# A change to a kernel

A Trainium2 kernel in Tile for eight cores. Each change is traced through the code before it is run; then its result is given, and at the end why.

## The inputs

From the reference program:

~~~python
D_MODEL = 2048
BATCH = 1
SEQ = 512
DEPTH = 1
MIX_WIDTH = D_MODEL
HG_DK = 128
HG_DV = 128
HG_HEADS = (MIX_WIDTH // 2) // HG_DV
HG_K = HG_HEADS * HG_DK
HG_V = HG_HEADS * HG_DV
GDN_DK = 128
GDN_DV = 128
GDN_HEADS = (MIX_WIDTH - HG_V) // GDN_DV
GDN_K = GDN_HEADS * GDN_DK
GDN_V = GDN_HEADS * GDN_DV
CONV_W = 4
CHUNK = 64
D_FF = 4 * D_MODEL
N_DIR = 2
EPS = 1e-6
IN_SPLITS = (HG_K, HG_K, HG_K, HG_V, HG_V,
             GDN_K, GDN_K, GDN_V, GDN_V,
             N_DIR * GDN_HEADS, N_DIR * GDN_HEADS)
IN_COLS = sum(IN_SPLITS)
kernel_name = "hymba_style_hgrn2_gated_deltanet_encoder_layer"
_first_inputs = setup_float32
_narrow_inputs = setup_float32
~~~

The reference program's inputs, by name, type and shape, before any split over the cores:

~~~text
x: bfloat16 [1, 512, 2048]
norm1_w: bfloat16 [1, 2048]
w_in: bfloat16 [1, 2048, 9248]
hg_lb_logits_fwd: bfloat16 [2, 1024]
hg_lb_logits_bwd: bfloat16 [2, 1024]
hg_norm_w: bfloat16 [1, 128]
gdn_conv_w: bfloat16 [1, 4, 3072]
gdn_a_log: bfloat16 [1, 2, 8]
gdn_dt_bias: bfloat16 [1, 2, 8]
gdn_norm_w: bfloat16 [1, 128]
w_out: bfloat16 [1, 2048, 2048]
norm2_w: bfloat16 [1, 2048]
w_mlp_in: bfloat16 [1, 2048, 8192]
w_mlp_out: bfloat16 [1, 8192, 2048]
final_norm_w: bfloat16 [2048]
~~~

## The kernel

This version passes the check below. Parts that the changes do not touch are left out, as marked.

~~~python
from contextlib import ExitStack
import numpy as np
import ml_dtypes
import concourse.bass as bass
import concourse.tile as tile
from concourse import mybir
ALL8 = ("core_a", "core_b", "hbm")
GROUPS = [list(range(8))]
BF = mybir.dt.bfloat16
F32 = mybir.dt.float32
U8 = mybir.dt.uint8
ACT = mybir.ActivationFunctionType
ALU = mybir.AluOpType
P, T, D, KT = 128, 512, 2048, 16
EPS = 1e-6
S_HQ, S_HFF, S_HFB, S_HI, S_HG, S_GQ, S_GK, S_GV, S_GZ = range(9)
def input_shard_spec():
    return {
        "hg_lb_logits_fwd": (None, ALL8),
        "hg_lb_logits_bwd": (None, ALL8),
        "gdn_a_log": (None, None, ALL8),
        "gdn_dt_bias": (None, None, ALL8),
        "x": (None, ("core_a", "core_b"), None),
        "norm1_w": (None, "hbm"),
        "norm2_w": (None, ALL8),
        "w_out": (None, None, ALL8),
        "w_mlp_in": (None, None, ALL8),
        "w_mlp_out": (None, None, ALL8),
        "final_norm_w": (ALL8,),
    }
def _const_bf():
    return np.eye(P).astype(ml_dtypes.bfloat16)
def _const_u8():
    r = np.arange(P)
    parts = []
    for l in range(7):
        sz = 1 << l
        cols = np.arange(P).reshape(-1, 2, sz)
        for kind in range(2):
            c = cols[:, 0 if kind == 0 else 1, :].reshape(-1)
            want = 1 if kind == 0 else 0
            m = ((r[:, None] // (2 * sz)) == (c[None, :] // (2 * sz))) & (((r[:, None] // sz) % 2) == want)
            parts.append(m)
    s, t = r[:, None], r[None, :]
    parts.append(s <= t)
    parts.append(s >= t)
    return np.concatenate(parts, 1).astype(np.uint8)
def kernel(tc, ins, outs):
    nc = tc.nc
    out = outs[0]
    V, S, G, PE = nc.vector, nc.scalar, nc.gpsimd, nc.tensor
    cbf_np, cu_np = _const_bf(), _const_u8()
    cbf_d = nc.inline_tensor(cbf_np, name="cbf_tab")
    cu_d = nc.inline_tensor(cu_np, name="cu_tab")
    pid_v = nc.vector.partition_id()
    with ExitStack() as top:
        wp = top.enter_context(tc.sbuf_pool(name="wp", bufs=1))
        cp = top.enter_context(tc.sbuf_pool(name="cp", bufs=1))
        pp = top.enter_context(tc.psum_pool(name="pp", bufs=1))
        ph1 = ExitStack()
        winp = top.enter_context(tc.sbuf_pool(name="winp", bufs=1))
        cq = ph1.enter_context(tc.sbuf_pool(name="cq", bufs=1))
        xst = ExitStack()
        xp = xst.enter_context(tc.sbuf_pool(name="xp", bufs=1))
        NB = {"s": 3, "h": 2, "a": 1}
        def psg(name, shape=(P, 512), dt=F32, tag="s"):
            return pp.tile(list(shape), dt, name=name, tag=tag, bufs=NB[tag])
        def psm(name, shape=(P, 512), dt=F32):
            return pp.tile(list(shape), dt, name=name, tag="mm", bufs=2)
        x = ins["x"]
        rows = cq.tile([64, P], BF, name="rows")
        cbf = cp.tile([P, cbf_np.shape[1]], BF, name="cbf")
        G.dma_start(out=cbf[:], in_=cbf_d[:, :])
        S.dma_start(out=rows[0:8, :], in_=ins["norm1_w"][0, :].rearrange("(a b) -> a b", b=P))
        S.preload_act_table_set("natural_log_exp_and_others")
        xq = winp.tile([P, 2, 1024], BF, name="xq", tag="whg")
        for f in range(2):
            nc.sync.dma_start(out=xq[:, f, :], in_=x[0, :, f * 1024:f * 1024 + 1024])
        pid = nc.sync.partition_id()
        ident = cbf[:, 0:128]
        w_in = ins["w_in"]
        wst = {}
        EV = KT * 256 + 32
        pair = {}
        def load_into(t_, si):
            wst[si] = t_
            nc.sync.dma_start(out=t_, in_=w_in[0, :, bass.ds(pid * P + si * 1024, P)].rearrange("(k p) c -> p k c", p=P))
        def load_stream(si):
            n_ = len(wst)
            if n_ % 2 == 0:
                pair[0] = winp.tile([P, EV], BF, name=f"wpair{n_ // 2}", tag=f"pair{n_ // 2}")
            load_into(pair[0][:, (n_ % 2) * 2048:(n_ % 2) * 2048 + 2048].rearrange("p (k c) -> p k c", c=P), si)
        load_stream(S_GK)
        wba = winp.tile([P, KT, 32], BF, name="wba", tag="wba")
        scal = cq.tile([P, 4], BF, name="scal")
        rows2 = cq.tile([32, P], BF, name="rows2")
        for s_ in (1, 0, 2):
            nc.sync.dma_start(out=rows2[4 * s_:4 + 4 * s_, :], in_=ins["gdn_conv_w"][0, :, bass.ds(pid * P + s_ * 1024, P)])
        nc.sync.dma_start(out=wba[:], in_=w_in[0, :, 9216:9248].rearrange("(k p) c -> p k c", p=P))
        nc.sync.dma_start(out=scal[:, 0:2], in_=ins["gdn_a_log"][0].rearrange("d h -> h d").partition_broadcast(P))
        nc.sync.dma_start(out=scal[:, 2:4], in_=ins["gdn_dt_bias"][0].rearrange("d h -> h d").partition_broadcast(P))
        cu = cq.tile([P, cu_np.shape[1]], U8, name="cu")
        nc.sync.dma_start(out=cu[:], in_=cu_d[:, :])
        G.dma_start(out=rows2[12:14, :], in_=ins["norm2_w"][0, :].rearrange("(a b) -> a b", b=P))
        G.dma_start(out=rows2[14:15, :], in_=ins["hg_norm_w"][:, :])
        G.dma_start(out=rows2[15:16, :], in_=ins["gdn_norm_w"][:, :])
        G.dma_start(out=rows2[16:18, :], in_=ins["hg_lb_logits_fwd"][:, :])
        G.dma_start(out=rows2[18:20, :], in_=ins["hg_lb_logits_bwd"][:, :])
        mk = cq.tile([P, 3, 2, P], BF, name="mk")
        tri, ntri, neg = [[mk[:, a, d, :] for d in range(2)] for a in range(3)]
        epsc = cp.tile([P, 2], F32, name="epsc")
        V.memset(epsc[:, 0:1], EPS)
        V.memset(epsc[:, 1:2], 128 * EPS)
        ones1 = cq.tile([P, P], BF, name="ones1")
        V.memset(ones1[:], 1.0)
        ones128 = cq.tile([P, P], BF, name="ones128")
        V.memset(ones128[:], 128.0)
        onesm = cp.tile([P, P], BF, name="onesm")
        V.memset(onesm[:], 1.0 / 128)
        zer = cq.tile([P, P], BF, name="zer")
        V.memset(zer[:], 0.0)
        rsF = cq.tile([P, T], BF, name="rsF")
        V.memset(rsF[:], 1.0)
        V.memset(rsF[:].rearrange("p (n c) -> p n c", c=128)[:, :, 0:1], 0.0)
        rsB = cq.tile([P, T], BF, name="rsB")
        V.memset(rsB[:], 1.0)
        V.memset(rsB[:].rearrange("p (n c) -> p n c", c=128)[:, :, 127:128], 0.0)
        def zero_bank(ap_):
            PE.matmul(ap_, zer[:], zer[:].unsqueeze(1).broadcast_to([P, 4, P]), start=True, stop=False, skip_group_check=True)
        hts = [winp.tile([P, 4, 2, 4, P], BF, name=f"ht{a}", tag=f"ht{a}") for a in range(2)]
        KA = [f * 8 + 2 * b + j for b in range(4) for j in range(2) for f in range(2)]
        KO = KA[::-1]
        def hk(kt):
            return hts[(kt % 8) // 4][:, :, kt // 8, kt % 4, :]
        xown8 = cp.tile([P, 8, 256], BF, name="xown8")
        cum = cq.tile([P, 14, 4, 64], U8, name="cum")
        ss1 = cp.tile([P, 4], F32, name="ss1")
        rstd1 = cp.tile([P, 1], F32, name="rstd1")
        junk = xp.tile([P, 1024], BF, name="junk")
        junk2 = xp.tile([P, 1024], BF, name="junk2")
        xs = xp.tile([P, 1024], BF, name="xs")
        vhg = winp.tile([P, 4, P], BF, name="vhg")
        bg = winp.tile([P, 4, 4], F32, name="bg")
        hs = [xp.tile([P, 2, P], BF, name=f"hs{b}") for b in range(4)]
        bgp = psg("bgp", (P, 4, 32), tag="h")
        def bg_mm(a):
            for tt in range(4):
                for kt in KA[4 * a:4 * a + 4]:
                    PE.matmul(bgp[:, tt, :], hk(kt)[:, tt, :], wba[:, kt, :], start=a + tt == 0 and kt == KA[0], stop=kt == KA[-1], skip_group_check=True)
        ET_ = mybir.EngineType
        with tc.collective(replica_groups=GROUPS, shared_outs=[hts[0][:], hts[1][:], xown8[:]], sems=5) as cc, \
                tc.manual_schedule(engines={ET_.PE, ET_.DVE, ET_.Activation, ET_.SP}):
            for q_ in range(2):
                sl = slice(q_ * 512, q_ * 512 + 512)
                S.activation(junk[:, sl], xq[:, q_, 0:512], ACT.Square, accum_out=ss1[:, q_:q_ + 1])
                V.scalar_tensor_tensor(out=junk2[:, sl], in0=xq[:, q_, 512:1024], scalar=1.0, in1=xq[:, q_, 512:1024],
                                       op0=ALU.mult, op1=ALU.mult, accum_out=ss1[:, 2 + q_:3 + q_])
            V.tensor_tensor(out=ss1[:, 0:1], in0=ss1[:, 0:1], in1=ss1[:, 2:3], op=ALU.add)
            V.scalar_tensor_tensor(out=ss1[:, 0:1], in0=ss1[:, 1:2], scalar=ss1[:, 0:1], in1=ss1[:, 3:4], op0=ALU.add, op1=ALU.add)
            rps = psg("rps", (P, 64), BF, "a")
            PE.transpose(rps[:, 0:8], rows[0:8, :], ident[0:8, 0:8])
            n1T = cq.tile([P, 8], F32, name="n1T")
            V.tensor_copy(n1T[:], rps[:, 0:8])
            S.activation(rstd1[:], ss1[:, 0:1], ACT.Ln, scale=1.0 / D, bias=epsc[:, 0:1])
            S.activation(rstd1[:], rstd1[:], ACT.Exp, scale=-0.5)
            for a in range(2):
                V.tensor_scalar(xs[:, 512 * a:512 * a + 512], xq[:].rearrange("p f c -> p (f c)")[:, bass.ds((pid_v % 2) * 1024 + 512 * a, 512)], rstd1[:, 0:1], None, op0=ALU.mult)
            for a in range(2):
                pst = psg(f"xT{a}", (P, 4, P), BF, "s")
                for j in range(4):
                    PE.transpose(pst[:, j], xs[:, (a * 4 + j) * P:(a * 4 + j + 1) * P], ident)
                for b in (2 * a, 2 * a + 1):
                    V.tensor_tensor(out=hs[b][:], in0=pst[:, 2 * b - 4 * a:2 * b - 4 * a + 2], in1=n1T[:, 2 * b:2 * b + 2].unsqueeze(2).broadcast_to([P, 2, P]), op=ALU.mult)
                    dst = hts[a][:, :, :, 2 * b - 4 * a:2 * b - 4 * a + 2, :].rearrange("p t f j c -> p (t f) j c")
                    inc = cc.remote_dma_broadcast_einops(dst, hs[b][:], remote_sem=cc.sems[b], repeat="R p j c -> S p R j c")
                    cc.wait_inc(cc.sems[b], inc, acquire=[dst])
            V.memset(pair[0][:, 2048:2049], 0.0)
            wps = psg("warm", tag="h")
            for i in range(5):
                PE.matmul(wps[:], ident, rsF[:], start=True, stop=True)
            x_sent = cc.last_trigger.ins
            with tc.issue_after(x_sent):
                cum_i = G.tensor_copy(cum[:], cu[:, 0:896].rearrange("p (a b) -> p a b", b=64).unsqueeze(2).broadcast_to([P, 14, 4, 64]))
            with tc.issue_after(cum_i.ins):
                inc = cc.remote_dma_broadcast_einops(xown8[:], xq[:].rearrange("p f c -> p (f c)"), remote_sem=cc.sems[4], rearrange="R p (S c) -> S p R c")
                cc.wait_inc(cc.sems[4], inc, acquire=[xown8[:]])
            xown = xown8[:, 0::2, :]
            if True:
                load_stream(S_HFF)
                load_stream(S_GQ)
                load_stream(S_GV)
                load_stream(S_HFB)
                load_stream(S_HI)
                load_stream(S_HQ)
                load_stream(S_GZ)
                load_into(winp.tile([P, KT, P], BF, name="whg", tag="whg")[:], S_HG)
                wo = wp.tile([P, KT, 256], BF, name="wo")
                nc.sync.dma_start(out=wo[:], in_=ins["w_out"][0].rearrange("(k p) c -> p k c", p=P))
                w1 = wp.tile([P, KT, 1024], BF, name="w1", tag="w1")
                for h in range(4):
                    nc.sync.dma_start(out=w1[:, 4 * h:4 * h + 4, :], in_=ins["w_mlp_in"][0, 512 * h:512 * h + 512, :].rearrange("(k p) c -> p k c", p=P))
                fnw = cp.tile([P, 256], BF, name="fnw")
                nc.sync.dma_start(out=fnw[:], in_=ins["final_norm_w"][0:256].partition_broadcast(P))
        xst.close()
        sp = ph1.enter_context(tc.sbuf_pool(name="sp", bufs=1, reuse_waits="tile"))
        rp2 = psg("rp2", (P, 64), BF, "a")
        PE.transpose(rp2[:, 0:20], rows2[0:20, :], ident[0:20, 0:20])
        cols = cp.tile([P, 20], F32, name="cols")
        V.tensor_copy(cols[:], rp2[:, 0:20])
        n2T = cols[:, 12:14]
        hgn, gdnn = cols[:, 14:15], cols[:, 15:16]
        CL = -40.0
        def tmp(name, tag, bufs):
            return sp.tile([P, T], F32, name=name, tag=tag, bufs=bufs)
        def proj(si, name, tag, bufs):
            ps = psm(name)
            for kt in KO:
                PE.matmul(ps[:], wst[si][:, kt, :], hk(kt), start=kt == KO[0], stop=kt == KO[-1])
            u = tmp(name + "_u", tag, bufs)
            with tc.high_priority(2000):
                V.tensor_scalar(u[:], ps[:], CL, None, op0=ALU.max)
            return u
        dg = cq.tile([P, 12, P], BF, name="dg")
        for i in (4, 5, 6, 7, 0, 1, 2, 3, 8, 9, 10, 11):
            V.tensor_scalar(dg[:, i, :], ident, cols[:, i:i + 1], None, op0=ALU.mult)
        def stream(si, name):
            ps = psm(name)
            ko = KA if si == S_GK else KO
            for kt in ko:
                PE.matmul(ps[:], wst[si][:, kt, :], hk(kt), start=kt == ko[0], stop=kt == ko[-1])
            u = sp.tile([P, T + 3], BF, name=name + "_pad", tag="upad", bufs=2)
            G.memset(u[:, 0:2], 0.0)
            G.memset(u[:, T + 2:T + 3], 0.0)
            with tc.high_priority(2000):
                S.copy(u[:, 2:T + 2], ps[:])
            return u
        def conv(u, name, cidx):
            pc = psg(name + "_c", tag="h" if cidx == 0 else "a")
            for j in range(4):
                PE.matmul(pc[:], dg[:, cidx * 4 + j, :], u[:, j:j + T], start=j == 0, stop=j == 3)
            return pc
        def conv_stream(si, name, cidx, outdt, pc=None):
            if pc is None:
                pc = conv(stream(si, name), name, cidx)
            uc, e = (tcb[:, 2, :], tcb[:, 3, :]) if cidx == 0 else (tcb[:, 0, :], tcb[:, 1, :])
            o = uc if outdt == F32 else sp.tile([P, T], outdt, name=name + "_s")[:]
            with tc.high_priority(400):
                V.tensor_scalar(uc, pc[:], CL, None, op0=ALU.max)
                S.activation(e, uc, ACT.Exp, scale=-1.0)
                S.activation(e, e, ACT.Ln, bias=1.0)
                S.activation(e, e, ACT.Exp, scale=-1.0)
                V.tensor_tensor(out=o, in0=uc, in1=e, op=ALU.mult)
            return o, e
        def l2n(oe, name, ones, eps):
            o, rn = oe
            sq = sp.tile([P, T], BF, name=name + "_sq", tag="sq", bufs=2)
            S.activation(sq[:], o, ACT.Square)
            pn = psg(name + "_n", tag="h")
            PE.matmul(pn[:], ones[:], sq[:], start=True, stop=True)
            S.activation(rn, pn[:], ACT.Ln, bias=eps)
            S.activation(rn, rn, ACT.Exp, scale=-0.5)
            r = sp.tile([P, T], BF, name=name + "_nb")
            V.tensor_tensor(out=r[:], in0=o, in1=rn, op=ALU.mult)
            return r
        for d in range(2):
            V.tensor_copy(tri[d], cu[:, 896 + d * P:1024 + d * P])
            V.tensor_scalar(ntri[d], tri[d], -1.0, 1.0, op0=ALU.mult, op1=ALU.add)
            V.tensor_scalar(neg[d], ntri[d], -1e9, None, op0=ALU.mult)
        gk_u = sp.tile([P, T + 3], BF, name="gk_pad", tag="upad", bufs=2)
        G.memset(gk_u[:, 0:2], 0.0)
        G.memset(gk_u[:, T + 2:T + 3], 0.0)
        gkp = psm("gk")
        gk_c = psg("gk_c", tag="a")
        with tc.manual_schedule(engines={ET_.PE, ET_.Activation, ET_.DVE}):
            for a in range(4):
                for kt in KA[4 * a:4 * a + 4]:
                    PE.matmul(gkp[:], wst[S_GK][:, kt, :], hk(kt), start=kt == KA[0], stop=kt == KA[-1])
                if a == 3:
                    S.copy(gk_u[:, 2:260], gkp[:, 0:258])
                    V.tensor_copy(gk_u[:, 260:T + 2], gkp[:, 258:T])
                bg_mm(a)
            V.tensor_copy(bg[:].unsqueeze(3), bgp[:].rearrange("p t (a h) -> p t a h", h=8)[:, :, :, bass.ds(pid_v, 1)])
            for h in range(2):
                for j in range(4):
                    PE.matmul(gk_c[:, h * 256:h * 256 + 256], dg[:, 4 + j, :], gk_u[:, h * 256 + j:h * 256 + j + 256], start=j == 0, stop=j == 3)
        tcb = winp.tile([P, 4, T], F32, name="tcb", tag="tcb")
        gk_uc, gk_e = tcb[:, 0, :], tcb[:, 1, :]
        kn_sq = sp.tile([P, T], BF, name="kn_sq", tag="sq", bufs=2)
        kn = sp.tile([P, T], BF, name="kn_nb")
        kn_n = psg("kn_n", tag="a")
        for h in range(2):
            sl = slice(h * 256, h * 256 + 256)
            u_, e_ = gk_uc[:, sl], gk_e[:, sl]
            V.tensor_scalar(u_, gk_c[:, sl], CL, None, op0=ALU.max)
            S.activation(e_, u_, ACT.Exp, scale=-1.0)
            S.activation(e_, e_, ACT.Ln, bias=1.0)
            S.activation(e_, e_, ACT.Exp, scale=-1.0)
            V.tensor_tensor(out=u_, in0=u_, in1=e_, op=ALU.mult)
            S.activation(kn_sq[:, sl], u_, ACT.Square)
            PE.matmul(kn_n[:, sl], ones1[:], kn_sq[:, sl], start=True, stop=True)
            S.activation(e_, kn_n[:, sl], ACT.Ln, bias=epsc[:, 0:1])
            S.activation(e_, e_, ACT.Exp, scale=-0.5)
            V.tensor_tensor(out=kn[:, sl], in0=u_, in1=e_, op=ALU.mult)
        beta = sp.tile([P, 4, 2], F32, name="beta")
        V.tensor_scalar(beta[:], bg[:, :, 0:2], CL, None, op0=ALU.max)
        S.activation(beta[:], beta[:], ACT.Exp, scale=-1.0)
        S.activation(beta[:], beta[:], ACT.Ln, bias=1.0)
        S.activation(beta[:], beta[:], ACT.Exp, scale=-1.0)
        nbeta = sp.tile([P, 4, 2], F32, name="nbeta")
        V.tensor_scalar(nbeta[:], beta[:], -1.0, None, op0=ALU.mult)
        za = sp.tile([P, 4, 2], F32, name="za")
        V.tensor_tensor(out=za[:], in0=bg[:, :, 2:4], in1=scal[:, 2:4].unsqueeze(1).broadcast_to([P, 4, 2]), op=ALU.add)
        ab = sp.tile([P, 4, 2], F32, name="ab")
        V.scalar_tensor_tensor(out=ab[:], in0=za[:], scalar=-1.0, in1=za[:], op0=ALU.mult, op1=ALU.max)
        S.activation(ab[:], ab[:], ACT.Exp, scale=-1.0)
        S.activation(ab[:], ab[:], ACT.Ln, bias=1.0)
        sfp = sp.tile([P, 4, 2], F32, name="sfp")
        V.scalar_tensor_tensor(out=sfp[:], in0=za[:], scalar=0.0, in1=ab[:], op0=ALU.max, op1=ALU.add)
        ea = sp.tile([P, 2], F32, name="ea")
        S.activation(ea[:], scal[:, 0:2], ACT.Exp)
        g = sp.tile([P, 2, 4], F32, name="g")
        V.scalar_tensor_tensor(out=g[:].rearrange("p d c -> p c d"), in0=sfp[:], scalar=-1.0,
                               in1=ea[:].unsqueeze(1).broadcast_to([P, 4, 2]), op0=ALU.mult, op1=ALU.mult)
        g3 = sp.tile([P, 2, 8], BF, name="g3")
        gr = sp.tile([P, 2, 8], F32, name="gr")
        gv = g[:].rearrange("p d c -> p (d c)")
        V.tensor_copy(g3[:, 0, :], gv)
        V.tensor_tensor(out=gr[:, 0, :], in0=gv, in1=g3[:, 0, :], op=ALU.subtract)
        V.tensor_copy(g3[:, 1, :], gr[:, 0, :])
        pcg = psg("pcg", (P, 2, 3, 4))
        for d in range(2):
            for i_, lh in enumerate((tri[d], ntri[d], ones1[:])):
                for k_ in range(2):
                    PE.matmul(pcg[:, d, i_, :], lh, g3[:, k_, d * 4:d * 4 + 4], start=k_ == 0, stop=k_ == 1)
        ngc = sp.tile([P, 2, 4], F32, name="ngc")
        V.tensor_scalar(ngc[:], pcg[:, :, 0, :], -1.0, None, op0=ALU.mult)
        ec = sp.tile([P, 2, 3, 4], F32, name="ec")
        S.activation(ec[:], pcg[:], ACT.Exp)
        egB, ET = [], []
        for d in range(2):
            pb = psg(f"gcB{d}", (P, 4, P))
            for c in range(4):
                for k_ in range(2):
                    PE.matmul(pb[:, c, :], g3[:, k_, d * 4 + c:d * 4 + c + 1].broadcast_to([P, P]), tri[d], start=c + k_ == 0, stop=False, skip_group_check=True)
            e_ = sp.tile([P, T], BF, name=f"egB{d}")
            S.activation(e_[:], pb[:].rearrange("p c t -> p (c t)"), ACT.Exp)
            egB.append(e_)
            for c in range(4):
                PE.matmul(pb[:, c, :], ident, neg[d], start=False, stop=True, skip_group_check=True)
            et = sp.tile([P, 4, P], BF, name=f"ET{d}")
            for c in range(4):
                S.activation(et[:, c, :], pb[:, c, :], ACT.Exp, bias=ngc[:, d, c:c + 1])
            ET.append(et)
        xn2T = cp.tile([P, 2, 4, P], BF, name="xn2T")
        idf2 = cp.tile([P, P], F32, name="idf2")
        G.tensor_copy(idf2[:], ident)
        pG = psg("pG", (P, 4, P))
        for c in range(4):
            PE.matmul(pG[:, c, :], kn[:, c * P:(c + 1) * P], kn[:, c * P:(c + 1) * P], start=True, stop=True)
        nat = []
        for d in range(2):
            n_ = sp.tile([P, 4, P], BF, name=f"nat{d}")
            for c in range(4):
                V.scalar_tensor_tensor(out=n_[:, c, :], in0=pG[:, c, :], scalar=nbeta[:, c, d:d + 1], in1=ET[d][:, c, :], op0=ALU.mult, op1=ALU.mult)
            nat.append(n_)
        pk = psg("pk", (P, 4, P), BF, "a")
        for c in range(4):
            PE.transpose(pk[:, c, :], kn[:, c * P:(c + 1) * P], ident)
        kT = sp.tile([P, 4, P], BF, name="kT")
        S.copy(kT[:], pk[:])
        kd, kst = [], []
        for d in range(2):
            a_ = sp.tile([P, 4, P], BF, name=f"kd{d}")
            G.tensor_tensor(out=a_[:], in0=kT[:], in1=ec[:, d, 0, :].unsqueeze(2).broadcast_to([P, 4, P]), op=ALU.mult)
            b_ = sp.tile([P, 4, P], BF, name=f"kst{d}")
            G.tensor_tensor(out=b_[:], in0=kT[:], in1=ec[:, d, 1, :].unsqueeze(2).broadcast_to([P, 4, P]), op=ALU.mult)
            kd.append(a_)
            kst.append(b_)
        X, Z, Y = [], [], []
        with tc.issue_after(x_sent):
            for d in range(2):
                x_ = sp.tile([P, 4, P], BF, name=f"X{d}")
                z_ = sp.tile([P, 4, P], BF, name=f"Z{d}")
                y_ = sp.tile([P, 4, P], BF, name=f"Y{d}")
                G.tensor_copy(x_[:], ident.unsqueeze(1).broadcast_to([P, 4, P]))
                G.tensor_copy(z_[:], ident.unsqueeze(1).broadcast_to([P, 4, P]))
                G.memset(y_[:], 0.0)
                X.append(x_)
                Z.append(z_)
                Y.append(y_)
        def colsel(t_, l, par):
            sz = 1 << l
            return t_[:].rearrange("p c (j b s) -> p (c j) b s", b=2, s=sz)[:, :, par, :]
        def lmask(l, kind):
            m = cu[:, (l * 2 + kind) * 64:(l * 2 + kind) * 64 + 64]
            return m
        def mview(ap_, l):
            return ap_.rearrange("p c (j s) -> p (c j) s", s=1 << l)
        def halfc(t_, l, par):
            return t_.rearrange("p (j b s) -> p j b s", b=2, s=1 << l)[:, :, par, :]
        for d in range(2):
            py = psg(f"py0{d}", (P, 4, P))
            for c in range(4):
                PE.matmul(py[:, c, :], nat[d][:, c, :], ident, start=True, stop=True)
            V.copy_predicated(colsel(X[d], 0, d), mview(cum[:, d], 0), colsel(py, 0, d))
            V.copy_predicated(colsel(Z[d], 0, 1 - d), mview(cum[:, 1 - d], 0), colsel(nat[d], 0, 1 - d))
        for l in range(1, 7):
            pys = []
            for d in range(2):
                py = psg(f"py{l}{d}", (P, 2, 4, 64))
                for c in range(4):
                    PE.matmul(py[:, 0, c, :], nat[d][:, c, :], halfc(X[d][:, c, :], l, d), start=True, stop=True)
                if l > 1:
                    for c in range(4):
                        PE.matmul(py[:, 1, c, :], X[d][:, c, :], halfc(ident, l - 1, 1 - d), start=True, stop=True)
                pys.append(py)
            for d in range(2):
                S.copy(colsel(Y[d], l, d), mview(pys[d][:, 0], l))
                if l > 1:
                    S.copy(colsel(Z[d], l - 1, 1 - d), mview(pys[d][:, 1], l - 1))
                pd = psg(f"pd{l}{d}", (P, 4, 64))
# ... lines 422 to 428 left out
                else:
                    V.copy_predicated(colsel(Z[d], l, 1 - d), mview(cum[:, l * 2 + 1 - d], l), mview(pd[:], l))
        uf = [proj(S_HFF, "hf0", "th", 5)]
        dl = sp.tile([P, 2], F32, name="dl")
        V.tensor_tensor(out=dl[:], in0=cols[:, 16:20:2], in1=cols[:, 17:20:2], op=ALU.subtract)
        V.tensor_scalar(dl[:], dl[:], CL, None, op0=ALU.max)
        lbt = sp.tile([P, 2], F32, name="lbt")
        S.activation(lbt[:], dl[:], ACT.Exp, scale=-1.0)
        S.activation(lbt[:], lbt[:], ACT.Ln, bias=1.0)
        nlk = sp.tile([P, 2], F32, name="nlk")
        V.scalar_tensor_tensor(out=nlk[:], in0=dl[:], scalar=-1.0, in1=lbt[:], op0=ALU.mult, op1=ALU.subtract)
# ... lines 440 to 467 left out
        for d in range(2):
            qk_ = sp.tile([P, 4, P], BF, name=f"qkT{d}")
            V.tensor_tensor(out=qk_[:], in0=pQ[:], in1=ET[d][:], op=ALU.mult)
            qkT.append(qk_)
            qe_ = sp.tile([P, T], BF, name=f"qe{d}")
# ... lines 473 to 478 left out
        vt = sp.tile([P, 4, P], BF, name="vt")
        S.copy(vt[:], pv[:])
        def x_own(h):
            pxo = psg(f"pxo{h}", (P, 2, 2, P), BF, "a")
            for j in range(2):
                for i_, tt in enumerate(HT[h]):
                    PE.transpose(pxo[:, j, i_, :], xown[:, tt, j * P:(j + 1) * P], ident)
            for j in range(2):
                S.activation(xn2T[:, j, HSEL[h], :], pxo[:, j], ACT.Copy, scale=n2T[:, j:j + 1])
        HSEL = [slice(1, 3), slice(0, 4, 3)]
        HT = [(1, 2), (0, 3)]
# ... lines 490 to 493 left out
        for d in range(2):
# ... lines 495 to 497 left out
            n_ = sp.tile([P, 4, P], BF, name=f"nw{d}")
            S.mul(n_[:], p_[:], -1.0)
            nw.append(n_)
        uw = []
        for d in range(2):
            p_ = psg(f"uw{d}", (P, 4, P))
            uw.append(p_)
        vn = [sp.tile([P, 4, P], BF, name=f"vn{d}") for d in range(2)]
# ... lines 506 to 513 left out
        for step in range(4):
            for d in range(2):
# ... lines 516 to 520 left out
                def omm(lh, rh):
                    cnt_o[c] += 1
                    PE.matmul(po[:, c, :], lh, rh, start=step + d == 0, stop=cnt_o[c] == (4 if c in (1, 2) else 3), skip_group_check=True)
                if step > 0:
                    omm(Sb[d][:], qe[d][:, c * P:(c + 1) * P])
                if step < 3:
                    pkv = psg(f"pkv{step}{d}", (P, P), tag="a")
                    PE.matmul(pkv[:], kst[d][:, c, :], vn[d][:, c, :], start=True, stop=True)
                    sb_ = sp.tile([P, P], BF, name=f"S{step}{d}", tag=f"S{d}", bufs=2)
# ... lines 530 to 536 left out
        for tt in range(4):
            for kt in KO:
                PE.matmul(hip[:, tt, :], hk(kt)[:, tt, :], wst[S_HI][:, kt, :], start=kt == KO[0], stop=kt == KO[-1])
        S.copy(vhg[:], hip[:])
        kxs, kos, fxs = [], [], []
        KB = [[(1, 0, 1), (2, 0, 2), (3, 0, 3)], [(2, 3, 4), (1, 2, 4), (0, 0, 4)]]
        for d in range(2):
# ... lines 544 to 553 left out
            fx = sp.tile([P, 68], F32, name=f"fx{d}")
# ... lines 555 to 564 left out
            k_ = sp.tile([P, T], BF, name=f"kx{d}")
            S.activation(k_[:], m_[:], ACT.Exp, scale=-1.0, bias=nlk[:, d:d + 1])
            k4 = k_[:].rearrange("p (n c) -> p n c", c=32)
            ks_ = sp.tile([P, T], BF, name=f"ksx{d}", tag="ksx", bufs=1)
            G.tensor_tensor(out=ks_[:].rearrange("p (n c) -> p n c", c=32), in0=k4, in1=fx[:, 16:32].unsqueeze(2).broadcast_to([P, 16, 32]), op=ALU.mult)
            ko = {}
            for i, j0, j1 in KB[d]:
                ko[i] = sp.tile([P, 4, (j1 - j0) * 32], BF, name=f"ko{d}{i}")
                G.tensor_tensor(out=ko[i][:].rearrange("p n (h c) -> p n h c", c=32), in0=k_[:].rearrange("p (n h c) -> p n h c", h=4, c=32)[:, :, j0:j1, :],
                                in1=offs[i].unsqueeze(3).broadcast_to([P, 4, j1 - j0, 32]), op=ALU.mult)
            S.activation(df[:], df[:], ACT.Exp)
            kxs.append(k_)
            kos.append(ko)
            fxs.append(fx)
            pt = psg(f"pt{d}", (P, 4, P), BF, "h")
            for p4 in range(4):
                PE.transpose(pt[:, p4, :], ks_[:, p4 * P:(p4 + 1) * P], ident)
            kt_ = sp.tile([P, 4, P], BF, name=f"kxT{d}")
# ... lines 583 to 587 left out
            sr = sp.tile([P, 4, P], BF, name=f"Sref{d}")
# ... lines 589 to 592 left out
            u_ = sp.tile([P, P], F32, name=f"U{d}")
# ... lines 594 to 597 left out
            Sref.append(sr)
        def c4(t_):
            return t_.rearrange("p (c t) -> p c t", c=4)
        qst = {}
        def hg_q(h):
            ps = psm(f"hq{h}", (P, 2, P))
            for kt in KO:
                PE.matmul(ps[:], wst[S_HQ][:, kt, :], hk(kt)[:, HSEL[h]], start=kt == KO[0], stop=kt == KO[-1])
            u = sp.tile([P, 2, P], F32, name=f"hq_u{h}", tag="tg", bufs=4)
            e = sp.tile([P, 2, P], F32, name=f"hq_e{h}", tag="tL", bufs=4)
            with tc.high_priority(400):
                V.tensor_scalar(u[:], ps[:], CL, None, op0=ALU.max)
                S.activation(e[:], u[:], ACT.Exp, scale=-1.0)
                S.activation(e[:], e[:], ACT.Ln, bias=1.0)
# ... lines 612 to 614 left out
            for d in range(2):
                fx = fxs[d]
                q_ = sp.tile([P, 2, P], BF, name=f"qx{h}{d}")
                V.tensor_tensor(out=q_[:], in0=u[:], in1=c4(hd_[d][:])[:, HSEL[h], :], op=ALU.mult)
                qi = sp.tile([P, 2, P], BF, name=f"qi{h}{d}")
# ... lines 620 to 624 left out
        def hg_attn(h):
            pa = psg(f"pa{h}", (P, 2, 2, P), tag="h")
            zero_bank(pa[:].rearrange("p d c t -> p (d c) t"))
            for d in range(2):
                k_, ko, q_ = kxs[d], kos[d], qst[h][0][d]
                for c_, c in enumerate(HT[h]):
                    for i in range(4):
# ... lines 632 to 636 left out
                    for i, j0, j1 in KB[d]:
                        PE.matmul(pa[j0 * 32:j1 * 32, d, c_, i * 32:i * 32 + 32], ko[i][:, c, :], q_[:, c_, i * 32:i * 32 + 32], start=False, stop=True,
                                  skip_group_check=True, tile_position=(0, j0 * 32))
            a_ = sp.tile([P, 2, 2, P], BF, name=f"aT{h}")
            with tc.issue_after(x_sent):
                G.memset(a_[:], 0.0)
            V.copy_predicated(a_[:], cu[:, 896:1152].rearrange("p (d t) -> p d t", d=2).unsqueeze(2).broadcast_to([P, 2, 2, P]), pa[:])
            qst[h] += (a_,)
        def hg_out(h):
            _, qis, a_ = qst[h]
            poh = psg(f"po_hg{h}", (P, 2, P), tag="h")
            for c_, n in enumerate(HT[h]):
                PE.matmul(poh[:, c_, :], vhg[:, n, :], a_[:, 0, c_, :], start=c_ == 0, stop=False, skip_group_check=True)
                PE.matmul(poh[:, c_, :], vhg[:, n, :], a_[:, 1, c_, :], start=False, stop=False, skip_group_check=True)
                if n > 0:
                    PE.matmul(poh[:, c_, :], Sref[0][:, n, :], qis[0][:, c_, :], start=False, stop=n == 3, skip_group_check=True)
                if n < 3:
                    PE.matmul(poh[:, c_, :], Sref[1][:, n, :], qis[1][:, c_, :], start=False, stop=True, skip_group_check=True)
            return poh
        mixh = [cp.tile([P, 2, P], BF, name=f"mixh{h}") for h in range(2)]
        mixg = [cp.tile([P, 2, P], BF, name=f"mixg{h}") for h in range(2)]
        def gate_stream(si, name, nw_, h):
            ps = psm(f"{name}{h}", (P, 2, P))
            for kt in KO:
                PE.matmul(ps[:], wst[si][:, kt, :], hk(kt)[:, HSEL[h]], start=kt == KO[0], stop=kt == KO[-1])
            u = sp.tile([P, 2, P], F32, name=f"{name}_u{h}", tag="tg", bufs=4)
            L = sp.tile([P, 2, P], F32, name=f"{name}_L{h}", tag="tL", bufs=4)
            with tc.high_priority(1000):
                V.tensor_scalar(u[:], ps[:], CL, None, op0=ALU.max)
                S.activation(L[:], u[:], ACT.Exp, scale=-1.0)
                S.activation(L[:], L[:], ACT.Ln, bias=1.0)
                V.tensor_scalar(u[:], u[:], nw_, None, op0=ALU.mult)
            return u, L
        def norm(po_ap, name, ptag, uL, dst, h, mid=None):
            w, L = uL
            sq = sp.tile([P, 2, P], BF, name=f"{name}_osq{h}", tag="sq2", bufs=2)
# ... lines 673 to 678 left out
            rn = sp.tile([P, 2, P], F32, name=f"{name}_orn{h}", tag="tn", bufs=2)
# ... lines 680 to 683 left out
        ex = [winp.tile([P, EV], BF, name=f"ex1_{j}", tag=f"pair{j}") for j in range(2)]
        evg, evh = [[ex[j][:, h * 2048:(h + 1) * 2048].rearrange("p (r c t) -> p r c t", r=8, c=2) for h in range(2)] for j in range(2)]
        ox = [cp.tile([P, 2, 2, P], F32, name=f"ox{h}") for h in range(2)]
        x2s = [cp.tile([P, 2, 2, P], BF, name=f"x2s{h}") for h in range(2)]
        ev2 = [winp.tile([P, EV], BF, name="ev2_0", tag="pair2")[:, 0:4096], winp.tile([P, 4096], BF, name="ev2_1", tag="tcb")[:]]
# ... lines 689 to 697 left out
        def mlp_in(h, f):
            ps = psm(f"mi{h}{f}", (P, 2, P))
            for kt in range(KT):
                PE.matmul(ps[:], w1[:, kt, f * P:(f + 1) * P], ev2[h][:, kt // 2, kt % 2], start=kt == 0, stop=kt == KT - 1)
            mi[h, f] = ps
        hid = winp.tile([P, EV], BF, name="hid", tag="pair3")[:, 0:4096].rearrange("p (a b c) -> p a b c", a=2, b=8)
        def mlp_act(h, f):
            ps = mi[h, f]
            rl = cp.tile([P, 256], F32, name=f"rl{h}{f}", tag="rl", bufs=2)
            S.activation(rl[:], ps[:].rearrange("p c t -> p (c t)"), ACT.Relu)
            V.tensor_tensor(out=hid[:, h, f, :], in0=rl[:], in1=rl[:], op=ALU.mult)
        ACT_PE_DVE = {ET_.PE, ET_.DVE, ET_.Activation}
# ... lines 710 to 712 left out
            def send(sem, dst, src, pat):
                inc = cc.remote_dma_broadcast_einops(dst, src, remote_sem=cc.sems[sem], repeat=pat)
                cc.wait_inc(cc.sems[sem], inc, acquire=[dst])
            def send_mix(h):
                send(3 * h, evg[h], mixg[h][:], "R p c t -> S p R c t")
                send(3 * h + 1, evh[h], mixh[h][:], "R p c t -> S p R c t")
            def out_proj(h):
                op = psg(f"op{h}", (P, 2, 2, P))
                for part, src in enumerate((evg[h], evh[h])):
                    for j in range(2):
                        for r in range(8):
                            PE.matmul(op[:, j], wo[:, 8 * (1 - part) + r, j * P:(j + 1) * P], src[:, r, :, :],
                                      start=part + j + r == 0, stop=part == 1 and r == 7, skip_group_check=True)
                for j in range(2):
                    V.scalar_tensor_tensor(out=x2s[h][:, j, :, :], in0=op[:, j], scalar=n2T[:, j:j + 1], in1=xn2T[:, j, HSEL[h], :], op0=ALU.mult, op1=ALU.add)
                send(3 * h + 2, ev2[h], x2s[h][:], "R p j c t -> S p R j c t")
                S.copy(ox[h][:], op[:])
# ... lines 730 to 750 left out
        w2 = [winp.tile([P, 16, 256], BF, name=f"w2_{h}", tag=f"ht{h}")[:] for h in range(2)] + [sp.tile([P, 16, 256], BF, name="w2_2")[:], winp.tile([P, EV], BF, name="w2_3", tag="pair0")[:, 0:4096].rearrange("p (a b) -> p a b", b=256)]
        def load_w2(h, eng):
            w2v = ins["w_mlp_out"][0].rearrange("(r f p) c -> p f r c", r=8, p=P)
            return [eng.dma_start(out=w2[h][:, 8 * j:8 * j + 8, :], in_=w2v[:, 2 * h + j, :, :]) for j in range(2)]
        x2 = sp.tile([P, 4, 256], F32, name="x2")
        ss2 = sp.tile([P, 4], F32, name="ss2")
        ssg = cp.tile([P, 8, 8], BF, name="ssg")
# ... lines 758 to 760 left out
        sst = sp.tile([P, 4], F32, name="sst")
        r2 = sp.tile([P, 4], F32, name="r2")
        hidg = [sp.tile([P, 8, 2, 256], BF, name=f"hidg{q_}")[:] for q_ in range(7)]
        hidg.append(winp.tile([P, EV], BF, name="hidg7", tag="pair1")[:, 0:4096].rearrange("p (a b c) -> p a b c", a=8, b=2))
        with tc.collective(replica_groups=GROUPS, shared_outs=hidg, sems=8) as cc:
            def residual(h):
                for i_, tt in enumerate(HT[h]):
                    px = psg(f"x2T{tt}", (P, 2, P), tag="h")
                    for j in range(2):
                        PE.transpose(px[:, j, :], ox[h][:, j, i_, :], idf2[:])
                    V.tensor_tensor(out=x2[:, tt, :], in0=px[:].rearrange("p j c -> p (j c)"), in1=xown[:, tt, :], op=ALU.add)
                    jk2 = sp.tile([P, 256], F32, name=f"jk2{tt}", tag="jk2", bufs=2)
                    S.activation(jk2[:], x2[:, tt, :], ACT.Square, accum_out=ss2[:, tt:tt + 1])
# ... lines 774 to 784 left out
        fint_ = wp.tile([P, KT * 1024], BF, name="fint", tag="w1")
        fint = fint_[:, 0:3 * 8 * 258].rearrange("p (n r c) -> p n r c", n=3, r=8)
        fin3 = [fint_[:, 8192 + 1040 * g_:8192 + 1040 * g_ + 1040].rearrange("p (r c) -> p r c", r=8) for g_ in range(2)]
        with tc.collective(replica_groups=GROUPS, shared_outs=[fint, *fin3, ssg[:]], sems=6) as cc, \
                tc.manual_schedule(engines={ET_.PE, ET_.DVE, ET_.Activation}):
            sss = cp.tile([P, 8], BF, name="sss")
# ... lines 791 to 797 left out
            def mlp_out(n_, tt):
                h, i_ = n_ // 2, n_ % 2
                nh = 2 if n_ == 3 else 1
                w_ = 256 // nh
                fs = sp.tile([P, 2, 130], BF, name=f"fs{tt}", tag="fs", bufs=4) if nh == 2 else sp.tile([P, 258], BF, name=f"fs{tt}", tag="fs", bufs=4)
                for g_ in range(nh):
                    c0 = g_ * w_
                    ps = psg(f"mo{tt}{g_}", (P, w_))
                    for q_ in range(4):
                        for fj in range(2):
                            for r in range(8):
                                PE.matmul(ps[:], hidg[h * 4 + q_][:, r, fj, i_ * P:(i_ + 1) * P], w2[q_][:, fj * 8 + r, c0:c0 + w_],
                                          start=q_ + fj + r == 0, stop=q_ == 3 and fj == 1 and r == 7)
                    y = sp.tile([P, w_], F32, name=f"y{tt}{g_}", tag="y", bufs=2)
                    V.scalar_tensor_tensor(out=y[:], in0=ps[:], scalar=r2[:, tt:tt + 1], in1=x2[:, tt, c0:c0 + w_], op0=ALU.mult, op1=ALU.add)
                    f_ = fs[:, g_, :] if nh == 2 else fs[:]
                    jk = sp.tile([P, 256], F32, name=f"jk{tt}{g_}", tag="jk2", bufs=2)
                    sf = sp.tile([P, 2], F32, name=f"sf{tt}{g_}", tag="sf", bufs=2)
# ... lines 816 to 818 left out
                    V.tensor_tensor(out=f_[:, w_ + 1:w_ + 2], in0=sf[:, 0:1], in1=f_[:, w_:w_ + 1], op=ALU.subtract)
                    k_ = n_ if nh == 1 else (3, 5)[g_]
                    dst = fint[:, n_] if nh == 1 else fin3[g_]
                    inc = cc.remote_dma_broadcast_einops(dst, f_, remote_sem=cc.sems[k_], repeat="R p c -> S p R c")
                    cc.wait_inc(cc.sems[k_], inc, acquire=[dst])
                    if n_ == 3 and g_ == 0:
                        final(2, order[2])
            def final3(tt):
                rf2 = sp.tile([P, 3], F32, name="rf3")
# ... lines 828 to 833 left out
                o_ = sp.tile([P, 8, 2, P], BF, name=f"o{tt}", tag="o", bufs=2)
                def cols_of(r0, r1):
                    return [(o_[:, r0:r1, g_, :], fin3[g_][:, r0:r1, 0:128]) for g_ in range(2)]
                def store(r0, r1):
                    nc.sync.dma_start(out=out[0, tt * P:(tt + 1) * P, 256 * r0:256 * r1], in_=o_[:, r0:r1].rearrange("p r g c -> p (r g c)"))
                for o__, f__ in cols_of(0, 4):
                    V.tensor_scalar(o__, f__, rf, None, op0=ALU.mult)
# ... lines 841 to 846 left out
            def final(n_, tt):
                rf = sp.tile([P, 1], F32, name=f"rf{tt}", tag="rf", bufs=2)
                V.reduce_sum(rf[:], fint[:, n_, :, 256:258], axis=mybir.AxisListType.XY)
                S.activation(rf[:], rf[:], ACT.Ln, scale=1.0 / D, bias=epsc[:, 0:1])
                S.activation(rf[:], rf[:], ACT.Exp, scale=-0.5)
                o_ = sp.tile([P, 8, 256], BF, name=f"o{tt}", tag="o", bufs=2)
                V.tensor_scalar(o_[:, 0:4, :], fint[:, n_, 0:4, 0:256], rf[:, 0:1], None, op0=ALU.mult)
                S.activation(o_[:, 4:8, :], fint[:, n_, 4:8, 0:256], ACT.Copy, scale=rf[:, 0:1])
                nc.sync.dma_start(out=out[0, tt * P:(tt + 1) * P, 0:1024], in_=o_[:, 0:4, :].rearrange("p r c -> p (r c)"))
                nc.sync.dma_start(out=out[0, tt * P:(tt + 1) * P, 1024:2048], in_=o_[:, 4:8, :].rearrange("p r c -> p (r c)"))
            order = (1, 2, 0, 3)
            for n_ in range(4):
                mlp_out(n_, order[n_])
                if 0 < n_ < 3:
                    final(n_ - 1, order[n_ - 1])
            final3(order[3])
~~~

## The check

Each version is built for the chip and then run in the instruction-level simulator with its race detector on. The run must end, and the outputs must be finite and agree with the reference within bounds. A version can fail by a data race, a semaphore race, a deadlock, NaN or inf, wrong values, a read of memory that it has not written, or a refusal by the build. The simulator fills memory that was never written with NaN and refuses most reads of bytes that still belong to an earlier tile. Tile gives a tile its slot at its first write; tiles of one tag take their slots in the order in which the code first writes them, while other ready work may be reordered; a deadlock over slots is found when the kernel is built.

## Change 1, to the kernel above

~~~diff
--- before.py
+++ after.py
@@ -82,14 +82,15 @@
         wst = {}
         EV = KT * 256 + 32
         pair = {}
-        def load_into(t_, si):
+        def load_into(t_, si, cuts=(0, KT)):
             wst[si] = t_
-            nc.sync.dma_start(out=t_, in_=w_in[0, :, bass.ds(pid * P + si * 1024, P)].rearrange("(k p) c -> p k c", p=P))
-        def load_stream(si):
+            for k0, k1 in zip(cuts[-2::-1], cuts[:0:-1]):
+                nc.sync.dma_start(out=t_[:, k0:k1, :], in_=w_in[0, k0 * P:k1 * P, bass.ds(pid * P + si * 1024, P)].rearrange("(k p) c -> p k c", p=P))
+        def load_stream(si, cuts=(0, KT)):
             n_ = len(wst)
             if n_ % 2 == 0:
                 pair[0] = winp.tile([P, EV], BF, name=f"wpair{n_ // 2}", tag=f"pair{n_ // 2}")
-            load_into(pair[0][:, (n_ % 2) * 2048:(n_ % 2) * 2048 + 2048].rearrange("p (k c) -> p k c", c=P), si)
+            load_into(pair[0][:, (n_ % 2) * 2048:(n_ % 2) * 2048 + 2048].rearrange("p (k c) -> p k c", c=P), si, cuts)
         load_stream(S_GK)
         wba = winp.tile([P, KT, 32], BF, name="wba", tag="wba")
         scal = cq.tile([P, 4], BF, name="scal")
@@ -100,7 +101,6 @@
         nc.sync.dma_start(out=scal[:, 0:2], in_=ins["gdn_a_log"][0].rearrange("d h -> h d").partition_broadcast(P))
         nc.sync.dma_start(out=scal[:, 2:4], in_=ins["gdn_dt_bias"][0].rearrange("d h -> h d").partition_broadcast(P))
         cu = cq.tile([P, cu_np.shape[1]], U8, name="cu")
-        nc.sync.dma_start(out=cu[:], in_=cu_d[:, :])
         G.dma_start(out=rows2[12:14, :], in_=ins["norm2_w"][0, :].rearrange("(a b) -> a b", b=P))
         G.dma_start(out=rows2[14:15, :], in_=ins["hg_norm_w"][:, :])
         G.dma_start(out=rows2[15:16, :], in_=ins["gdn_norm_w"][:, :])
@@ -174,7 +174,9 @@
                     dst = hts[a][:, :, :, 2 * b - 4 * a:2 * b - 4 * a + 2, :].rearrange("p t f j c -> p (t f) j c")
                     inc = cc.remote_dma_broadcast_einops(dst, hs[b][:], remote_sem=cc.sems[b], repeat="R p j c -> S p R j c")
                     cc.wait_inc(cc.sems[b], inc, acquire=[dst])
-            V.memset(pair[0][:, 2048:2049], 0.0)
+            V.memset(pair[0][:, 2048:2048 + 3 * 640].rearrange("p (a b) -> p a b", b=640)[:, :, 0:1], 0.0)
+            load_stream(S_HFF, (0, 5, 10, KT))
+            nc.sync.dma_start(out=cu[:], in_=cu_d[:, :])
             wps = psg("warm", tag="h")
             for i in range(5):
                 PE.matmul(wps[:], ident, rsF[:], start=True, stop=True)
@@ -186,7 +188,6 @@
                 cc.wait_inc(cc.sems[4], inc, acquire=[xown8[:]])
             xown = xown8[:, 0::2, :]
             if True:
-                load_stream(S_HFF)
                 load_stream(S_GQ)
                 load_stream(S_GV)
                 load_stream(S_HFB)
@@ -214,8 +215,9 @@
             return sp.tile([P, T], F32, name=name, tag=tag, bufs=bufs)
         def proj(si, name, tag, bufs):
             ps = psm(name)
-            for kt in KO:
-                PE.matmul(ps[:], wst[si][:, kt, :], hk(kt), start=kt == KO[0], stop=kt == KO[-1])
+            ko = range(KT - 1, -1, -1)
+            for kt in ko:
+                PE.matmul(ps[:], wst[si][:, kt, :], hk(kt), start=kt == ko[0], stop=kt == ko[-1])
             u = tmp(name + "_u", tag, bufs)
             with tc.high_priority(2000):
                 V.tensor_scalar(u[:], ps[:], CL, None, op0=ALU.max)
~~~

### Trace

1. The diff, hunk by hunk.
   - `load_into` gains `cuts` and issues one SP DMA per pair from `zip(cuts[-2::-1], cuts[:0:-1])`. `load_stream` passes `cuts` through. Touched: the `pair*` and `whg` slots and rows of `w_in`.
   - The load of `cu` (SBUF, pool `cq`) is removed from before the collective.
   - The one-element memset at column 2048 of `wpair0` becomes three elements, step 640. After it come `load_stream(S_HFF, (0, 5, 10, KT))` and the `cu` load, all before the `warm` matmuls.
   - `load_stream(S_HFF)` leaves its old place, ahead of `S_GQ`.
   - `proj` walks `kt` from 15 to 0 instead of over `KO`. Touched: PSUM tag `mm`, `wst[si]`, `hts`.

2. Do the cuts cover all sixteen k-tiles exactly once? With the default `(0, 16)`, `cuts[-2::-1]` is `(0,)` and `cuts[:0:-1]` is `(16,)`: one DMA over `t_[:, 0:16, :]`, with DRAM rows 0 to 2048, which is the old full transfer. With `(0, 5, 10, 16)` the two tuples are `(10, 5, 0)` and `(16, 10, 5)`. The pairs are (10,16), (5,10), (0,5).
   - The first trip reads rows 1280:2048, 768 rows, so k = 6, against a destination of [128, 6, 128].
   - The middle trip reads rows 640:1280, k = 5.
   - The last reads rows 0:640, k = 5.
   
   The sum is 16, and source and destination use the same `k0`, so k-tile 10 of the weights lands in slice 10. The partition dimension stays dim 0 with 128 rows, as the Trainium skill's DMA page asks of an SBUF-side pattern. The column start `pid * P + si * 1024` still uses SP's own `pid`.

3. Does the moved `load_stream(S_HFF)` still get the same slot half? `wst` holds only `S_GK` at that point, so `n_` = 1, `n_ % 2` = 1, and no new tile is made. `pair[0]` is `wpair0`, and the destination is columns 2048:4096. The next call, `S_GQ`, sees `n_` = 2 and makes `wpair1` with tag `pair1`. The sequence of keys in `wst` is unchanged, so the later `pair1`, `pair2` and `pair3` assignments keep their positions.

4. Is the strided memset legal, and does it stay inside the tile? The slice is 2048:2048+1920 = 2048:3968, and `EV` = 4128. The view is [128, 3, 640], then `[:, :, 0:1]` gives [128, 3, 1], at columns 2048, 2688 and 3328. This is a bf16 write by VectorE into SBUF at even byte addresses, with the partitions from dim 0. The element alignment rule on the Trainium skill's SBUF page is met.

5. Could a memset zero survive over a weight, or race a DMA? The pieces occupy 2048:2688 (k 0 to 5), 2688:3328 (k 5 to 10) and 3328:4096 (k 10 to 16). Each of the three memset columns is the first column of one piece. The memset is written before `load_stream(S_HFF, ...)`, so each DMA has its own write-after-write dependency on the memset, and Tile keeps each behind it. The data arrives after the zeros and covers all three columns. The `S_GK` half, 0:2048, is not touched. The three DMAs write disjoint columns, so their mutual completion order is irrelevant.

6. Who writes `cu` before each read? Between its old load and its new one stand the constants, the norm, the transposes and the broadcasts; none of them names `cu`. The first reader is `cum_i`, the GpSimd copy from `cu[:, 0:896]`, later in the code than the new load. The `tri` copies, `lmask` and the `copy_predicated` masks in `hg_attn` come later still. The tile has its own name in `cq` with no earlier owner. Tile therefore sees write-then-read, and the reads wait for the DMA to complete.

7. Can the new ordering on SP close a cycle? SP is under `manual_schedule`, so its order there is the three `S_HFF` pieces, `cu`, `S_GQ` and so on.
   - The first piece waits for `V.memset`. That sits on VectorE behind the four `hs[b]` products, which need `xq`, `rows`, `cbf`, PE transposes and the activations. `xq` was issued earlier on SP; `rows` comes by ACT and `cbf` by GpSimd. None needs `cu` or `S_HFF`.
   - `cum_i` now waits for `cu`, and the `xown8` broadcast is issued after `cum_i`. Later on SP, the load into `whg`, which shares the tag with `xq`, waits for that broadcast to finish reading `xq`.
   - So the chain is memset, `S_HFF`, `cu`, `cum_i`, broadcast, release of `xq`, `S_HG`. `cu` stands ahead of `S_HG` on the in-order SP stream, so the chain runs one way. Had `cu` been behind `S_HG`, the chain would have closed on itself; the printed order prevents that.
   
   Across cores, the broadcast on `cc.sems[4]` is delayed equally by local loads that depend on no peer. No peer-to-peer wait is added.

8. Does the early SP work disturb the collective's semaphores? The increments and waits on `cc.sems[0]` to `cc.sems[4]` are unaltered, one broadcast and one `wait_inc` each. `x_sent = cc.last_trigger.ins` still follows the broadcast of `b` = 3; the new lines in between are ordinary SP DMAs and not `cc` calls. Their completion semaphores are Tile's own, so no wait can be met by a different increment.

9. Neighbours: on VectorE the memset stays behind the `hs` products and has no tensor input, so the two-SBUF-input hazard does not concern it. On PE, the `warm` matmuls read `ident` and `rsF`, both written earlier.

10. Is `proj` still one clean accumulation group? `ko` is `range(15, -1, -1)`; `ko[0]` = 15 and `ko[-1]` = 0. The first matmul at kt = 15 has start, kt = 8 has neither flag, and kt = 0 has stop. Sixteen distinct k-tiles are used.
    - `hk(15)` is `hts[1][:, :, 1, 3, :]`, `hk(8)` is `hts[0][:, :, 1, 0, :]`, and `hk(0)` is `hts[0][:, :, 0, 0, :]`. Weight index and activation index are the same `kt`, so the sum is the same with another fp32 rounding order.
    - Output is [128, 512] fp32, one 2 KiB bank, in its own `mm` tile. The Trainium skill's PSUM page has the first matmul clear the bits, and kt = 15 does so.
    
    Weights for kt 15 to 10 come from the DMA issued first, but the matmuls depend on each writing DMA through Tile, so the result does not rest on arrival order. The two shared activation tiles were received through `acquire=[dst]`, and every `hts` region has that acquire regardless of walking order. The other `proj` callers are left out; `proj` itself has no per-caller state that the new order alters.

11. No new tile is made, so space is unchanged. The riskiest new access is the three-piece `S_HFF` load over the memset columns, closed by the step of 640 matching five k-tiles of 128; next is the late `cu`, closed by its place ahead of `cum_i` and the `whg` load. No fault follows from the printed lines, so the forecast is that the version passes.

Verdict before the run: it passes the check (chance of passing: 91 in 100).

### Result

The version passed the check.

## Why change 1 passed

A near version read memory that it had not written, or went out of bounds:

~~~text
concourse.bass_interp.WorkerFailure: Worker process crashed during simulation: 1 (exit code 1), 2 (exit code 1), 3 (exit code 1), 4 (exit code 1), 5 (exit code 1), 6 (exit code 1), 7 (exit code 1), 8 (exit code 1)
Worker 1 raised RuntimeError: Attempt to read data for sbuf tensor cu_135 (id: 13) accessed memory that's uninitialized
(The other workers' errors are in this exception's `raised`, and on stderr.)
~~~

From that version to this one:

~~~diff
--- before.py
+++ after.py
@@ -176,4 +176,6 @@
                     cc.wait_inc(cc.sems[b], inc, acquire=[dst])
             V.memset(pair[0][:, 2048:2048 + 3 * 640].rearrange("p (a b) -> p a b", b=640)[:, :, 0:1], 0.0)
+            load_stream(S_HFF, (0, 5, 10, KT))
+            nc.sync.dma_start(out=cu[:], in_=cu_d[:, :])
             wps = psg("warm", tag="h")
             for i in range(5):
@@ -187,6 +189,4 @@
             xown = xown8[:, 0::2, :]
             if True:
-                load_stream(S_HFF, (0, 5, 10, KT))
-                nc.sync.dma_start(out=cu[:], in_=cu_d[:, :])
                 load_stream(S_GQ)
                 load_stream(S_GV)
~~~

The change could most easily have broken at `cu`. Its load is taken away from before the collective, and the only writer is now `nc.sync.dma_start(out=cu[:], in_=cu_d[:, :])`, placed just after `load_stream(S_HFF, (0, 5, 10, KT))`. The first reader is `cum_i = G.tensor_copy(cum[:], cu[:, 0:896]...)`. Tile derives a dependency from the order in which the code traces accesses, so the write must stand above that copy. Here it does, and the copy waits for the DMA.

The near version differs only in where these two lines stand: inside `if True:`, below `cum_i`. There the copy is traced before any write of `cu`, so it has nothing to wait for. The message fits: all eight workers crashed, and the one error printed, worker 1's, says that `cu_135` "accessed memory that's uninitialized". It names the tensor, not the instruction; but `cum_i` is the only reader of `cu` between the two places of the load, so it is the one read that the near version leaves without a write before it. Traced below the copy, the load is only a write after that read.

The rest holds by counts: the pieces 10 to 16, 5 to 10 and 0 to 5 cover sixteen k-tiles once, the memset columns 2048, 2688 and 3328 lie one in each piece, and `proj` starts at 15 and stops at 0.

The trace in hindsight. The forecast was right. Step 6 decided it: it set the moved `cu` load against `cum_i`, the place where the near version fails.

Step 7 is false in one part: "Had `cu` been behind `S_HG`, the chain would have closed on itself". A load traced below `cum_i` gives that copy no write to wait for; the near run shows an uninitialized read, not a cycle. Its order for the passing version is right.

Recounted and correct: pieces of 6, 5 and 5 k-tiles; 768 and 640 rows; memset columns 2048, 2688, 3328 within `EV` = 4128.

Step 10 leaves the other `proj` callers to left-out lines. The result settles the checker's doubts about the SP order and `cu`; timing on the chip is not run.

To carry over. When a tile's load is moved later in Tile code, check that it still stands above the first reader in trace order, helper copies on other engines included; a read traced before the write gets no wait for it.
